# Weight streaming ring: deeper prefetch, with the low part of the float32r split written over the raw unit

A Trainium2 kernel in raw Bass, reviewed for correctness before it was run.

## The reference

~~~python
import jax, jax.numpy as jnp
from jax import lax
import numpy as np
D_MODEL = 1024
BATCH = 1
SEQ = 256
DEPTH = 2
N_MIXERS = 2
N_ATTN_LAYERS = (DEPTH + 1) // 2
N_HGRN_LAYERS = DEPTH // 2
DILATED_GROUPS = ((128, 1), (512, 4), (2048, 16))
N_GROUPS = len(DILATED_GROUPS)
ATTN_HEADS = 8
ATTN_HEAD_DIM = D_MODEL // ATTN_HEADS
ATTN_WIDTH = ATTN_HEADS * ATTN_HEAD_DIM
NUM_BUCKETS = 32
MAX_DISTANCE = 2048
HGRN_HEADS = 8
HGRN_KDIM = 128
HGRN_VDIM = D_MODEL // HGRN_HEADS
HGRN_FWD = HGRN_HEADS * HGRN_KDIM
HGRN_CHUNK = 64
FFN_HIDDEN = ((8 * D_MODEL // 3 + 255) // 256) * 256
RMS_EPS = 1e-6
kernel_name = "hybrid_dilated_attn_hgrn2_swiglu_adaln"
def rms_norm(x, gain, eps=RMS_EPS):
    xf = x.astype(jnp.float32)
    y = xf * lax.rsqrt(jnp.mean(xf * xf, axis=-1, keepdims=True) + eps)
    return (y * gain.astype(jnp.float32)).astype(x.dtype)
def t5_bucket(dist):
    n = np.asarray(dist, dtype=np.int64)
    max_exact = NUM_BUCKETS // 2
    large = max_exact + (np.log(np.maximum(n, 1) / max_exact)
                         / np.log(MAX_DISTANCE / max_exact)
                         * (NUM_BUCKETS - max_exact)).astype(np.int64)
    large = np.minimum(large, NUM_BUCKETS - 1)
    return np.where(n < max_exact, n, large).astype(np.int32)
def dilated_window_group(q, k, v, bias_j, window, dilation):
    B, S, H, Dh = q.shape
    d = dilation
    blk = window // dilation
    span = d * blk
    s_pad = -(-S // span) * span
    pad = s_pad - S
    if pad:
        padw = ((0, 0), (0, pad), (0, 0), (0, 0))
        q, k, v = jnp.pad(q, padw), jnp.pad(k, padw), jnp.pad(v, padw)
    L = s_pad // d
    nb = L // blk
    def to_sub(t):
        X = t.shape[-1]
        return t.reshape(B, L, d, H, X).transpose(0, 2, 1, 3, 4).reshape(B, d, nb, blk, H, X)
    def from_sub(t):
        X = t.shape[-1]
        return t.reshape(B, d, L, H, X).transpose(0, 2, 1, 3, 4).reshape(B, s_pad, H, X)[:, :S]
    qb, kb, vb = to_sub(q), to_sub(k), to_sub(v)
    def with_prev(t):
        prev = jnp.concatenate([jnp.zeros_like(t[:, :, :1]), t[:, :, :-1]], axis=2)
        return jnp.concatenate([prev, t], axis=3)
    kk, vv = with_prev(kb), with_prev(vb)
    qi = np.arange(blk)[:, None]
    ki = np.arange(2 * blk)[None, :]
    j = blk + qi - ki
    band = (j >= 0) & (j <= blk)
    mask = np.broadcast_to(band, (nb, blk, 2 * blk)).copy()
    mask[0, :, :blk] = False
    mask = jnp.asarray(mask.reshape(1, 1, nb, blk, 1, 2 * blk))
    bias = bias_j[np.clip(j, 0, blk)].transpose(0, 2, 1)
    s = jnp.einsum('brnqhd,brnkhd->brnqhk', qb, kk) * (Dh ** -0.5) + bias
    s = jnp.where(mask, s, -jnp.inf)
    m = jnp.max(s, axis=-1, keepdims=True)
    p = jnp.exp(s - m)
    l = jnp.sum(p, axis=-1, keepdims=True)
    o = jnp.einsum('brnqhk,brnkhd->brnqhd', p, vv) / l
    return from_sub(o), from_sub(m), from_sub(l)
def dilated_attention(h, w_qkv, w_out, q_gain, k_gain, rel_bias):
    B, S, _ = h.shape
    qkv = (h @ w_qkv).astype(jnp.float32).reshape(B, S, N_GROUPS, 3, ATTN_HEADS, ATTN_HEAD_DIM)
    outs, maxes, dens = [], [], []
    for g, (window, dil) in enumerate(DILATED_GROUPS):
        q = rms_norm(qkv[:, :, g, 0], q_gain[g])
        k = rms_norm(qkv[:, :, g, 1], k_gain[g])
        v = qkv[:, :, g, 2]
        steps = window // dil
        bucket = t5_bucket(np.arange(steps + 1) * dil)
        bias_j = rel_bias[bucket, g * ATTN_HEADS:(g + 1) * ATTN_HEADS].astype(jnp.float32)
        o, m, l = dilated_window_group(q, k, v, bias_j, window, dil)
        outs.append(o); maxes.append(m); dens.append(l)
    o = jnp.stack(outs)
    m = jnp.stack(maxes)
    l = jnp.stack(dens)
    wts = l * jnp.exp(m - jnp.max(m, axis=0, keepdims=True))
    out = jnp.sum(wts * o, axis=0) / jnp.sum(wts, axis=0)
    return out.reshape(B, S, ATTN_WIDTH).astype(h.dtype) @ w_out
def hgrn2_mixer(h, w_in, w_out, gnorm_gain, lower_bound):
    B, S, _ = h.shape
    proj = h @ w_in
    q, f, i, g = jnp.split(proj, [HGRN_FWD, 2 * HGRN_FWD, 2 * HGRN_FWD + D_MODEL], axis=-1)
    q = jax.nn.silu(q.astype(jnp.float32))
    lb = lower_bound.astype(jnp.float32)
    fg = lb + (1.0 - lb) * jax.nn.sigmoid(f.astype(jnp.float32))
    logf = jnp.log(fg)
    kin = 1.0 - fg
    nc = S // HGRN_CHUNK
    def chunk(t, dim):
        t = t.reshape(B, S, HGRN_HEADS, dim).transpose(0, 2, 1, 3)
        return jnp.moveaxis(t.reshape(B, HGRN_HEADS, nc, HGRN_CHUNK, dim), 2, 0)
    qc, kc, gc = chunk(q, HGRN_KDIM), chunk(kin, HGRN_KDIM), chunk(logf, HGRN_KDIM)
    vc = chunk(i.astype(jnp.float32), HGRN_VDIM)
    tri = jnp.asarray(np.tril(np.ones((HGRN_CHUNK, HGRN_CHUNK), dtype=bool))[None, None, :, :, None])
    def step(state, xs):
        qq, kq, vq, gq = xs
        G = jnp.cumsum(gq, axis=2)
        diff = G[:, :, :, None, :] - G[:, :, None, :, :]
        decay = jnp.exp(jnp.where(tri, diff, -jnp.inf))
        A = jnp.einsum('bhtk,bhsk,bhtsk->bhts', qq, kq, decay)
        o = jnp.einsum('bhts,bhsv->bhtv', A, vq) + jnp.einsum('bhtk,bhkv->bhtv', qq * jnp.exp(G), state)
        G_last = G[:, :, -1:, :]
        new_state = (jnp.exp(G_last[:, :, 0, :])[..., None] * state
                     + jnp.einsum('bhsk,bhsv->bhkv', kq * jnp.exp(G_last - G), vq))
        return new_state, o
    state0 = jnp.zeros((B, HGRN_HEADS, HGRN_KDIM, HGRN_VDIM), jnp.float32)
    _, o = lax.scan(step, state0, (qc, kc, vc, gc))
    o = jnp.moveaxis(o, 0, 2).reshape(B, HGRN_HEADS, S, HGRN_VDIM).transpose(0, 2, 1, 3)
    o = rms_norm(o, gnorm_gain).reshape(B, S, D_MODEL)
    o = o * jax.nn.silu(g.astype(jnp.float32))
    return o.astype(h.dtype) @ w_out
def swiglu(h, w1, w3, w2):
    return (jax.nn.silu(h @ w1) * (h @ w3)) @ w2
def setup_inputs(seed: int = 0) -> dict:
    key = jax.random.key(seed)
    ks = jax.random.split(key, 20)
    f32 = jnp.float32
    def nrm(k, shape, fan_in, mult=1.0):
        return jax.random.normal(k, shape, f32) * (mult * fan_in ** -0.5)
    def gain(k, shape):
        return 1.0 + 0.05 * jax.random.normal(k, shape, f32)
    return {
        "x": jax.random.normal(ks[0], (BATCH, SEQ, D_MODEL), f32),
        "c": jax.random.normal(ks[1], (BATCH, D_MODEL), f32),
        "rel_bias": 0.5 * jax.random.normal(ks[2], (NUM_BUCKETS, N_GROUPS * ATTN_HEADS), f32),
        "ada_w": nrm(ks[3], (DEPTH, D_MODEL, 6 * D_MODEL), D_MODEL, 0.5),
        "ada_b": 0.02 * jax.random.normal(ks[4], (DEPTH, 6 * D_MODEL), f32),
        "norm_mix": gain(ks[5], (DEPTH, D_MODEL)),
        "norm_ffn": gain(ks[6], (DEPTH, D_MODEL)),
        "attn_w_qkv": nrm(ks[7], (N_ATTN_LAYERS, D_MODEL, N_GROUPS * 3 * ATTN_WIDTH), D_MODEL),
        "attn_w_out": nrm(ks[8], (N_ATTN_LAYERS, ATTN_WIDTH, D_MODEL), ATTN_WIDTH),
        "attn_q_gain": gain(ks[9], (N_ATTN_LAYERS, N_GROUPS, ATTN_HEAD_DIM)),
        "attn_k_gain": gain(ks[10], (N_ATTN_LAYERS, N_GROUPS, ATTN_HEAD_DIM)),
        "hgrn_w_in": nrm(ks[11], (N_HGRN_LAYERS, D_MODEL, 2 * HGRN_FWD + 2 * D_MODEL), D_MODEL),
        "hgrn_w_out": nrm(ks[12], (N_HGRN_LAYERS, D_MODEL, D_MODEL), D_MODEL),
        "hgrn_gnorm": gain(ks[13], (N_HGRN_LAYERS, HGRN_VDIM)),
        "hgrn_lower_bounds": jax.random.normal(ks[14], (DEPTH, HGRN_FWD), f32),
        "ffn_w1": nrm(ks[15], (DEPTH, D_MODEL, FFN_HIDDEN), D_MODEL),
        "ffn_w3": nrm(ks[16], (DEPTH, D_MODEL, FFN_HIDDEN), D_MODEL),
        "ffn_w2": nrm(ks[17], (DEPTH, FFN_HIDDEN, D_MODEL), FFN_HIDDEN),
    }
def reference(x, c, rel_bias, ada_w, ada_b, norm_mix, norm_ffn, attn_w_qkv, attn_w_out,
              attn_q_gain, attn_k_gain, hgrn_w_in, hgrn_w_out, hgrn_gnorm, hgrn_lower_bounds,
              ffn_w1, ffn_w3, ffn_w2):
    p = jax.nn.softmax(hgrn_lower_bounds.astype(jnp.float32), axis=0)
    lbs = jnp.cumsum(p, axis=0) - p[0]
    c_act = jax.nn.silu(c)
    for i in range(DEPTH):
        mod = c_act @ ada_w[i] + ada_b[i]
        sh1, sc1, g1, sh2, sc2, g2 = jnp.split(mod[:, None, :], 6, axis=-1)
        h = rms_norm(x, norm_mix[i]) * (1.0 + sc1) + sh1
        a = i // N_MIXERS
        if i % N_MIXERS == 0:
            y = dilated_attention(h, attn_w_qkv[a], attn_w_out[a], attn_q_gain[a],
                                  attn_k_gain[a], rel_bias)
        else:
            y = hgrn2_mixer(h, hgrn_w_in[a], hgrn_w_out[a], hgrn_gnorm[a], lbs[i])
        x = x + g1 * y
        h = rms_norm(x, norm_ffn[i]) * (1.0 + sc2) + sh2
        x = x + g2 * swiglu(h, ffn_w1[i], ffn_w3[i], ffn_w2[i])
    return x
_drawn_inputs = setup_inputs
def setup_inputs(seed=0):
    import zlib
    import numpy as np
    out = dict(_drawn_inputs(seed))
    spreads = {}
    factors = {'norm_mix': 4.039,
     'attn_q_gain': 8.0,
     'attn_k_gain': 8.0,
     'hgrn_gnorm': 5.375,
     'hgrn_lower_bounds': 3.429,
     'norm_ffn': 3.932}
    for name, (base, spread) in spreads.items():
        noise = np.random.default_rng([zlib.crc32(name.encode()), seed]).standard_normal(out[name].shape)
        drawn = base * np.exp(spread * noise) if base else spread * noise
        out[name] = __import__('jax').numpy.asarray(drawn.astype(out[name].dtype))
    for name, factor in factors.items():
        out[name] = (out[name] * factor).astype(out[name].dtype)
    return out
~~~

## The kernel before

This version passed the check below.

Parts that the change does not touch are left out, as marked.

~~~python
from contextlib import ExitStack
import numpy as np
import concourse.bass as bass
from concourse import mybir
ALU = mybir.AluOpType
ACT = mybir.ActivationFunctionType
AX_X = mybir.AxisListType.X
F32 = mybir.dt.float32
F32R = mybir.dt.float32r
I32 = mybir.dt.int32
P = 128
SEQ = 256
D = 1024
KC = D // P
T = SEQ // P
HEADS = 8
GROUPS = ((128, 1), (512, 4), (2048, 16))
NG = len(GROUPS)
BUCKETS = 32
MAX_DISTANCE = 2048
F = ((8 * D // 3 + 255) // 256) * 256
FC = 256
NF = F // FC
EPS = 1e-6
MASKED = -1e30
UNIT = 2048
RAW = 3
SPL = 3
AHEAD = 2
PAIRS = HEADS // 2
QU = 9
ADA_COLS = D
FIRST = 8
ADA_RING = 2
ADA_BLOCKS = 6 * D // ADA_COLS
ADA_LATE = 2 * KC + PAIRS * QU + 4
LEVELS = 8
PRODUCTS = LEVELS + 2
M_OUT0 = PAIRS * QU
M_FFN0 = M_OUT0 + 4
M_IN = M_FFN0 + 3 * NF
M_OUT1 = M_IN + 16
M_FFN1 = M_OUT1 + 4
UNITS = M_FFN1 + 3 * NF
def distance_table():
    table = np.zeros((NG * BUCKETS + NG, 2 * P + P - 1), np.float32)
    exact = BUCKETS // 2
    for g, (window, dil) in enumerate(GROUPS):
        for i in range(table.shape[1]):
            dist = 2 * P - 1 - i
            if dist < 0 or dist > window or dist % dil:
                table[NG * BUCKETS + g, i] = 1.0
                continue
            large = exact + int(np.log(max(dist, 1) / exact) / np.log(MAX_DISTANCE / exact) * (BUCKETS - exact))
            table[g * BUCKETS + (dist if dist < exact else min(large, BUCKETS - 1)), i] = 1.0
    return table
def mask_rows():
    rows = np.zeros((NG, NG * HEADS), np.float32)
    for g in range(NG):
        rows[g, g * HEADS:(g + 1) * HEADS] = MASKED
    return rows
def pair_masks():
    masks = [np.eye(P, dtype=np.int32)]
    s = np.arange(P)[:, None]
    for level in range(1, LEVELS):
        h = gh(level)
        t = np.arange(P).reshape(-1, 2, h)[:, 1].reshape(1, -1)
        masks.append(((s // (2 * h) == t // (2 * h)) & (s % (2 * h) < h)).astype(np.int32))
    return np.concatenate(masks, axis=1)
def gh(level):
    return 1 << (level - 1)
def hybrid_trunk(nc, a, out):
    TABLE = 2 * P + P - 1
    GH = NG * HEADS
    with ExitStack() as ctx:
        def sb(name, shape, dt=F32):
            return ctx.enter_context(nc.sbuf_tensor(name, shape, dt))
        def sem(name):
            return ctx.enter_context(nc.semaphore(name))
        bank = [ctx.enter_context(nc.psum_tensor(f"bank{i}", [P, 512], F32)) for i in range(8)]
        raw = sb("raw", [P, RAW, UNIT])
        whi = sb("whi", [P, SPL, UNIT], F32R)
        wlo = sb("wlo", [P, SPL, UNIT], F32R)
        ada_w = sb("ada_w", [P, ADA_RING, ADA_COLS])
        acc = sb("acc", [P, 2, ADA_COLS])
        x = sb("x", [P, T, D])
        hT_hi = sb("hT_hi", [P, KC, SEQ], F32R)
        hT_lo = sb("hT_lo", [P, KC, SEQ], F32R)
        oT_hi = sb("oT_hi", [P, KC, SEQ], F32R)
        oT_lo = sb("oT_lo", [P, KC, SEQ], F32R)
        gate = sb("gate", [P, 2, D])
        ident = sb("ident", [P, P])
        ones = sb("ones", [P, P])
        rows = sb("rows", [64, P])
        cols = sb("cols", [P, 64])
        cact = sb("cact", [P, KC])
        mod_a = sb("mod_a", [P, 2, 2, KC])
        mod_b = sb("mod_b", [P, 2, 2, KC])
        lb = sb("lb", [P, 2, KC])
        lbd = sb("lbd", [P, KC])
        small = sb("small", [P, 64])
        eps = sb("eps", [P, 1])
        late_gate = sb("late_gate", [P, D])
        arena = sb("arena", [P, 14336])
        def part(at, shape):
            v = arena[:, at:at + int(np.prod(shape))]
            if len(shape) > 1:
                names = "abcd"[:len(shape)]
                v = v.rearrange(f"p ({' '.join(names)}) -> p {' '.join(names)}",
                                **{k: n for k, n in zip(names, shape)})
            return v
        hT = part(0, [KC, SEQ])
        xn = part(3072, [T, D])
        first_w = [part(at, [ADA_COLS]) for at in (0, 1024, 2048, 5120, 6144, 7168, 8192, 11264)]
        qT = part(0, [2, NG, 2 * SEQ])
        kT = part(3072, [2, NG, 2 * SEQ])
        vN = part(6144, [2, T, NG * 2 * P])
# ... lines 118 to 135 left out
        Am = part(12288, [3, 512])
        sq = sb("sq", [P, T, 512])
        masks = sb("masks", [P, (LEVELS + 1) * P // 2], I32)
        def hidT(v, n):
            return v[:, 2 * (n % 2):2 * (n % 2) + 2, :]
        scratch = nc.dram_tensor("bias_rows", (GH, TABLE), F32, kind="Internal").ap()
        raw_in = [sem(f"raw_in{i}") for i in range(RAW)]
        ada_in = [sem(f"ada_in{i}") for i in range(ADA_RING)]
        first_in = [sem(f"first_in{i}") for i in range(FIRST)]
        bias_in = [sem(f"bias_in{i}") for i in range(2)]
        names = """x_in rows_in masks_in rel_in tab_out out_done
            rounded split pe_unit
            pool_setup
            cols_t cols_s cact_s lbd_s lb_s
# ... lines 150 to 156 left out
            r_nat r_tr r_tev r_fg r_k r_ln r_G r_D r_E r_q r_mm r_A r_zero r_X r_o r_oev r_osq r_ored r_oln r_orstd
            r_on r_otr r_ohi r_olo""".split()
        s = {n: sem(n) for n in names}
        block = ctx.enter_context(nc.Block())
        def cols_of(w, c0, n, k0, nk):
            return w.rearrange("(k p) n -> p k n", p=P)[:, k0:k0 + nk, c0:c0 + n]
        def pieces(m):
            if m < M_OUT0:
# ... lines 165 to 186 left out
            if r < 2:
                return r, 0
            if r == 3 * NF - 1:
                return 2, NF - 1
            j, k = divmod(r + 1, 3)
            return (k, j) if k < 2 else (2, j - 1)
        def hidden_after(r):
            kind, j = ffn_step(r)
            return 0 if r == 2 else j + 1 if kind == 2 and j < NF - 1 else None
        need, came = [], [0] * RAW
        for m in range(UNITS):
            came[m % RAW] += 16 * len(pieces(m))
            need.append(came[m % RAW])
        def load_bias(sp, h):
            if h >= 2:
                sp.wait_ge(s["att_nm"], 2 * (h - 1))
            skewed = bass.AP(scratch.tensor, h * TABLE, [[1, P], [HEADS * TABLE, NG], [1, SEQ]])
            sp.dma_start(bias[:, h % 2], skewed).then_inc(bias_in[h % 2], 16)
        @block.sync
        def _(sp):
            sp.dma_start(x[:], a["x"][0].rearrange("(t p) d -> p t d", p=P)).then_inc(s["x_in"], 16)
            for n, (name, r0, nr) in enumerate(ROWS):
                src = a[name].rearrange(ROW_AP[name], d=P)
                sp.dma_start(rows[r0:r0 + nr, :], src).then_inc(s["rows_in"], 16)
            for g in range(NG):
                sp.wait_ge(s["pool_setup"], 4)
                sp.dma_start(rel3[g * BUCKETS:(g + 1) * BUCKETS, g * HEADS:(g + 1) * HEADS],
                             a["rel_bias"][:, g * HEADS:(g + 1) * HEADS]).then_inc(s["rel_in"], 16)
            sp.dma_start(rel3[NG * BUCKETS:, :], a["mask_rows"]).then_inc(s["rel_in"], 16)
            sp.dma_start(tabw, a["distance_table"]).then_inc(s["rel_in"], 16)
            for m in range(UNITS):
                if m == 0:
                    sp.wait_ge(s["ada_used"], KC)
                if m >= RAW:
                    sp.wait_ge(s["split"], m - RAW + 1)
                for src, nk, c0, n in pieces(m):
                    slot = raw[:, m % RAW, :].rearrange("p (k n) -> p k n", k=nk)
                    sp.dma_start(slot[:, :, c0:c0 + n], src).then_inc(raw_in[m % RAW], 16)
                if m == 2:
                    sp.dma_start(masks[:], a["pair_masks"]).then_inc(s["masks_in"], 16)
                    sp.wait_ge(s["tab_cp"], 1)
                    sp.dma_start(scratch, tabT).then_inc(s["tab_out"], 16)
                    sp.wait_ge(s["tab_out"], 16)
                    load_bias(sp, 0)
                    load_bias(sp, 1)
                for h in range(2, HEADS):
                    if m == QU * (h // 2 + 1) + 4 * (h % 2):
                        load_bias(sp, h)
            for t in range(T):
                sp.wait_ge(s["res"], 4 * 3 + 2 * (t + 1))
                sp.dma_start(out[0, t * P:(t + 1) * P, :], x[:, t]).then_inc(s["out_done"], 16)
            sp.wait_ge(s["out_done"], 16 * T)
        @block.gpsimd
        def _(pool):
            pool.memset(ident[:], 0.0).then_inc(s["pool_setup"], 1)
            pool.memset(ones[:], 1.0).then_inc(s["pool_setup"], 1)
            pool.memset(eps[:], EPS).then_inc(s["pool_setup"], 1)
            pool.memset(rel3, 0.0).then_inc(s["pool_setup"], 1)
            pool.wait_ge(s["pool_setup"], 1)
            pool.affine_select(out=ident[:], in_=ident[:], compare_op=ALU.not_equal, fill=1.0, base=0,
                               pattern=[[-1, P]], channel_multiplier=1).then_inc(s["pool_setup"], 1)
            for n in range(2 * ADA_BLOCKS * KC):
                layer, b, k = n // (ADA_BLOCKS * KC), n // KC % ADA_BLOCKS, n % KC
                if k == 0:
                    blk = ADA_BLOCKS * layer + b
                    if blk >= 2:
                        pool.wait_ge(s["ada_red"], tasks_until(blk - 2))
                        pool.memset(acc[:, blk % 2], 0.0).then_inc(s["ada_zero"], 1)
                    pool.wait_ge(s["ada_zero"], max(1, blk))
# ... lines 256 to 267 left out
            def rec_diff(half, level):
                E, G = rE[:, level % 2], rG[half]
# ... lines 270 to 272 left out
                if level < LEVELS:
                    h = gh(level)
                    v = lambda y: y.rearrange("p (b two h) -> p b two h", two=2, h=h)
                    mid = v(G)[:, :, 0, h - 1:h].to_broadcast([P, 1024 // (2 * h), h])
                    pool.tensor_tensor(v(E)[:, :, 0, :], mid, v(G)[:, :, 0, :], ALU.subtract)
                    i = pool.tensor_tensor(v(E)[:, :, 1, :], v(G)[:, :, 1, :], mid, ALU.subtract)
                else:
                    v = lambda y: y.rearrange("p (h t n) -> p h t n", t=2, n=P)
                    end = v(G)[:, :, 0, P - 1:P].to_broadcast([P, 4, P])
                    pool.tensor_tensor(v(E)[:, :, 0, :], end, v(G)[:, :, 0, :], ALU.subtract)
                    i = pool.tensor_copy(v(E)[:, :, 1, :], v(G)[:, :, 1, :])
                i.then_inc(s["r_D"], 1)
            for half in range(2):
                for level in range(1, LEVELS + 1):
                    rec_diff(half, level)
        PURE = PAIRS * QU
        def chunk_end(n):
            pr, c = divmod(n, 5)
            return pr * QU + (2 * c + 2 if c < 4 else 9)
        def blocks_of(qt):
            return [(g, kt) for g in range(NG) for kt in range(qt + 1)]
        LATE = 4 * (PAIRS - 1)
        def second(J):
            return J > LATE and J % 2 == 1
        def before(J):
            return J - 1 if J > LATE else J
        def probs(J):
            return (part(9216, [384]), part(9600, [384])) if second(J) else (prob, probT)
        def stat(J, i):
            c = (48 if second(J) else 24) + i
            return small[:, c:c + 1]
        def score_bank(J):
            return bank[6] if second(J) else bank[4]
        def out_bank(J):
            return bank[6][:, 384:512] if second(J) else bank[7][:, 0:P]
        @block.tensor
        def _(pe):
            def unit(m, lhs_hi, lhs_lo, nk, k0, n, dst, first, last, tiles=range(T), tile_done=None):
                sl = m % SPL
                w = [v[:, sl, :].rearrange("p (k n) -> p k n", k=nk) for v in (whi, wlo)]
                pe.wait_ge(s["split"], m + 1)
                for t in tiles:
                    for k in range(nk):
                        hi = lhs_hi[:, k0 + k, t * P:(t + 1) * P]
                        lo = lhs_lo[:, k0 + k, t * P:(t + 1) * P]
                        for c, d in enumerate(dst[t]):
                            cut = slice(c * 512, c * 512 + n)
                            for q, (l, r) in enumerate(((hi, w[0]), (hi, w[1]), (lo, w[0]))):
                                mm = nc.tensor.matmul(d[:, 0:n], l, r[:, k, cut],
                                                      start=first and k == 0 and q == 0,
                                                      stop=last and k == nk - 1 and q == 2)
                    if t == 0 and tile_done is not None:
                        mm.then_inc(s[tile_done], 1)
                if t == T - 1:
                    mm.then_inc(s["pe_unit"], 1)
            def norm_t(q, t):
                pe.wait_ge(s["xn_s"], 2 * q + t + 1)
                if q and t:
                    pe.wait_ge(s["ada_ev"], pv[1])
                for g in range(2):
                    for k in range(4):
                        c = (4 * g + k) * P
                        mm = nc.tensor.transpose(bank[4 + 2 * t + g][:, k * P:(k + 1) * P], xn[:, t, c:c + P], ident[:])
                    mm.then_inc(s["xn_tr"], 1)
            def first_units(q, m, dst):
                for t in range(T):
                    for j in range(2):
                        if q and (t, j) == (0, 1):
                            norm_t(q, 1)
                        pe.wait_ge(s["xn_lo"], 4 * q + 2 * t + j + 1)
                        unit(m + j, hT_hi, hT_lo, 4, 4 * j, 512, dst, j == 0, j == 1, tiles=(t,))
            pv = [0, 0]
            def reduce_task(r, b=7):
                blk, kind, half = TASKS[r]
# ... lines 347 to 370 left out
            def qkv_unit(m):
# ... lines 372 to 379 left out
                b = 2 * (n % 2)
                nk, w = (8, 256) if j == 8 else (4, 512)
                unit(m, hT_hi, hT_lo, nk, 0 if j == 8 else 4 * (j % 2), w, [[bank[b]], [bank[b + 1]]],
                     j % 2 == 0, j % 2 == 1 or j == 8)
            def qk_transposes(n, which):
# ... lines 385 to 428 left out
            def qkv_extra(m):
                pr, j = divmod(m, QU)
                if pr >= 1:
                    J = 4 * (pr - 1) + j // 2
# ... lines 433 to 447 left out
            Y = [[bank[0], bank[1]], [bank[2], bank[3]]]
# ... lines 449 to 616 left out
        def _(act):
            count = {}
            def copy(dst, src):
                return nc.scalar.activation(dst, src, ACT.Copy)
            def round_unit(m):
                if m >= UNITS:
                    return
                act.wait_ge(raw_in[m % RAW], need[m])
                if m >= SPL:
                    act.wait_ge(s["pe_unit"], m - SPL + 1)
                copy(whi[:, m % SPL, :], raw[:, m % RAW, :]).then_inc(s["rounded"], 1)
            def ada_row(r):
                blk, _, half = TASKS[r]
# ... lines 630 to 645 left out
                junk = part(2048, [D]) if q else sq[:, :, :].rearrange("p a b -> p (a b)")
                nc.scalar.activation(junk, x[:, t], ACT.Square, accum_out=small[:, t:t + 1]
                                     ).then_inc(s["xn_ssq"], 1)
                act.wait_ge(s["xn_ssq"], 2 * q + t + 1)
                rsqrt(small[:, 2 + t:3 + t], small[:, t:t + 1], "xn_ln", "xn_rstd", 2 * q + t, 1.0 / D)
            def norm_round(q, t):
                layer, sub = q // 2, q % 2
                cut = slice(t * P, (t + 1) * P)
                act.wait_ge(s["xn_tr"], 4 * q + 2 * t + 2)
                if q == 0:
                    act.wait_ge(s["xn_aff"], t + 1)
                    copy(hT_hi[:, 0:4, cut], hT[:, 0:4, cut]).then_inc(s["xn_hi"], 1)
                    act.wait_ge(s["ada_ev"], 3)
                for kc in range(4, KC):
                    i = nc.scalar.activation(hT[:, kc, cut], bank[5 + 2 * t][:, (kc - 4) * P:(kc - 3) * P],
                                             ACT.Identity, bias=mod_b[:, layer, sub, kc:kc + 1],
                                             scale=mod_a[:, layer, sub, kc:kc + 1])
                i.then_inc(s["xn_aff_s"], 1)
                if q:
                    act.wait_ge(s["xn_aff"], 2 * q + t + 1)
                    copy(hT_hi[:, 0:4, cut], hT[:, 0:4, cut]).then_inc(s["xn_hi"], 1)
                act.wait_ge(s["xn_aff_s"], 2 * q + t + 1)
                copy(hT_hi[:, 4:8, cut], hT[:, 4:8, cut]).then_inc(s["xn_hi"], 1)
            act.wait_ge(s["cols_s"], 1)
            nc.scalar.activation(cact[:], cols[:, 0:KC], ACT.Silu).then_inc(s["cact_s"], 1)
            act.wait_ge(s["lbd_s"], 1)
            nc.scalar.activation(lb[:, 0, :], lbd[:], ACT.Sigmoid).then_inc(s["lb_s"], 1)
            nc.scalar.preload_act_table_set("natural_log_exp_and_others")
            for t in range(T):
                norm_stats(0, t)
            round_unit(0)
            norm_round(0, 0)
            round_unit(1)
            norm_round(0, 1)
            def qk_square(n):
                act.wait_ge(s["pe_unit"], chunk_end(5 * (n // 3) + n % 3))
                if n:
                    act.wait_ge(s["qk_red"], n)
                b = 2 * ((5 * (n // 3) + n % 3) % 2)
                for t in range(T):
                    i = nc.scalar.activation(sq[:, t], bank[b + t][:], ACT.Square)
                i.then_inc(s["qk_sq"], 1)
            def qk_rsqrt(n):
                act.wait_ge(s["qk_red"], n + 1)
                if n:
                    act.wait_ge(s["qk_norm"], n)
                rsqrt(small[:, 16:24], small[:, 8:16], "qk_ln", "qk_rstd", n, 1.0 / P)
            def qk_evac(n, which):
                pr, g = divmod(n, 3)
                act.wait_ge(s["qk_tr"], 2 * n + which + 1)
                if pr >= 2:
                    act.wait_ge(s["att_s"], 4 * (pr - 1))
                view = lambda y: y.rearrange("p (b t) -> p b t", t=P)
                dst, src = view((qT, kT)[which][:, pr % 2, g, :]), view(bank[6][:])
                if which == 0:
                    src = src[:, :, ::-1]
                nc.scalar.activation(dst, src, ACT.Copy, scale=gains[:, which * NG + g:which * NG + g + 1]
                                     ).then_inc(s["qk_tev"], 1)
            def v_evac(pr, c):
                n = 5 * pr + 3 + c
                act.wait_ge(s["pe_unit"], chunk_end(n))
                if pr >= 2:
                    act.wait_ge(s["att_pv"], 4 * (pr - 1))
                b = 2 * (n % 2)
                for t in range(T):
                    i = copy(vN[:, pr % 2, t, 512:768], bank[b + t][:, 0:256]) if c else \
                        copy(vN[:, pr % 2, t, 0:512], bank[b + t][:])
                i.then_inc(s["v_ev"], 1)
            def att_exp(J):
# ... lines 715 to 732 left out
            def qkv_extra(m):
# ... lines 734 to 738 left out
                if pr >= 1:
                    J = 4 * (pr - 1) + j // 2
# ... lines 741 to 753 left out
            for m in range(PURE):
                round_unit(m + AHEAD)
                qkv_extra(m)
            round_unit(M_OUT0 + AHEAD)
            att_exp(LATE)
            att_exp(LATE + 1)
            round_unit(M_OUT0 + 1 + AHEAD)
            att_evac(LATE)
            att_evac(LATE + 1)
            att_out(LATE)
            att_out(LATE + 1)
            round_unit(M_OUT0 + 2 + AHEAD)
            att_exp(LATE + 2)
            att_exp(LATE + 3)
# ... lines 768 to 770 left out
            att_out(LATE + 3)
            round_unit(M_OUT0 + 3 + AHEAD)
            def ffn(f, base):
                norm_stats(2 * f + 1, 0)
# ... lines 775 to 782 left out
                for r in range(3 * NF):
                    kind, j = ffn_step(r)
                    round_unit(base + r + AHEAD)
                    if kind == 1:
                        n = NF * f + j
                        act.wait_ge(s["pe_unit"], base + r + 1)
                        if n:
                            act.wait_ge(s["f_hid"], n)
# ... lines 791 to 794 left out
                    if jt is not None:
                        n = NF * f + jt
                        act.wait_ge(s["f_tr"], n + 1)
                        if n >= 2:
                            act.wait_ge(s["pe_unit"], base_of(n - 2) + 1)
                        copy(hidT(oT_hi, n), bank[6][:].rearrange("p (k t) -> p k t", k=2)).then_inc(s["f_hi"], 1)
            ffn(0, M_FFN0)
# ... lines 802 to 847 left out
            def rec_chunk(c):
                act.wait_ge(s["pe_unit"], M_IN + 2 * c + 2)
                b = 2 * (c % 2)
                if c in (1, 3, 4):
# ... lines 852 to 866 left out
            for step in range(16):
# ... lines 868 to 871 left out
                for half, o in products_at(step):
                    if o >= 2:
                        rec_exp(half, o - 1)
                round_unit(M_IN + step + AHEAD)
                if step == 9:
                    rec_transposed(2)
                if step in (3, 9):
                    rec_log(step // 9)
                if step == 12:
                    rec_out(0)
                if step == 13:
                    rec_rsqrt(0)
                if step == 15:
                    for t in range(T):
                        rec_out_round(0, t)
                if step % 2:
                    rec_chunk(step // 2)
            rec_cross(1)
            round_unit(M_OUT1 + AHEAD)
            round_unit(M_OUT1 + 1 + AHEAD)
            rec_out(1)
            rec_rsqrt(1)
            for t in range(T):
                rec_out_round(1, t)
            round_unit(M_OUT1 + 2 + AHEAD)
            round_unit(M_OUT1 + 3 + AHEAD)
            ffn(1, M_FFN1)
        @block.vector
        def _(dve):
            def fp(v):
                return v.bitcast(F32)
            def split_unit(m):
                if m >= UNITS:
                    return
                dve.wait_ge(s["rounded"], m + 1)
                nc.vector.tensor_tensor(wlo[:, m % SPL, :], raw[:, m % RAW, :], fp(whi[:, m % SPL, :]), ALU.subtract
                                        ).then_inc(s["split"], 1)
            def ada_op(n):
                blk, k = divmod(n, KC)
                if n < 2 * KC:
                    w = first_w[n % FIRST]
                    dve.wait_ge(first_in[n % FIRST], 16 * (n // FIRST + 1))
                else:
                    w = ada_w[:, n % ADA_RING]
                    dve.wait_ge(ada_in[n % ADA_RING], 16 * ((n - 2 * KC) // ADA_RING + 1))
                if k == 0:
                    dve.wait_ge(s[f"adab_in{blk % 2}"], 16 * (blk // 2 + 1))
                if n < 2 * KC:
                    for half, signal in enumerate(("ada_half", "ada_used")):
                        if n:
                            dve.wait_ge(s[signal], n)
                        cut = slice(half * 512, (half + 1) * 512)
                        nc.vector.scalar_tensor_tensor(out=acc[:, blk % 2, cut], in0=w[:, cut],
                                                       scalar=cact[:, k:k + 1], in1=acc[:, blk % 2, cut],
                                                       op0=ALU.mult, op1=ALU.add).then_inc(s[signal], 1)
                    return
                dve.wait_ge(s["ada_used"], n)
                nc.vector.scalar_tensor_tensor(out=acc[:, blk % 2], in0=w, scalar=cact[:, k:k + 1],
                                               in1=acc[:, blk % 2], op0=ALU.mult, op1=ALU.add
                                               ).then_inc(s["ada_used"], 1)
            def ada_evac(r, b=7):
                blk, kind, half = TASKS[r]
                layer = blk // ADA_BLOCKS
                dve.wait_ge(s["ada_red"], r + 1)
                src = bank[b][:, 0:KC]
                if blk == 1:
                    c = half // P
                    i = scale_gain(layer, 0, bank[b][:, 0:kind], c, kind)
                    i.then_inc(s["ada_ev"], 1)
                    return
# ... lines 942 to 980 left out
            def norm_rest(q, t):
                for g in range(2):
                    dve.wait_ge(s["xn_hi"], 4 * q + 2 * t + g + 1)
                    v = lambda y: y[:, 4 * g:4 * g + 4, t * P:(t + 1) * P]
                    nc.vector.tensor_tensor(v(hT_lo), v(hT), fp(v(hT_hi)), ALU.subtract).then_inc(s["xn_lo"], 1)
            def boundary(q, last_unit):
                residual(q - 1, last_unit, range(3))
# ... lines 988 to 992 left out
                norm_rest(q, 0)
                split_unit(last_unit + AHEAD)
                norm_scale(q, 1)
                norm_affine(q, 1)
                norm_rest(q, 1)
            def residual(q, last_unit, blocks):
                g = gate[:, 0, :] if q % 2 == 0 else (gate[:, 1, :] if q == 1 else late_gate)
                for b in blocks:
# ... lines 1001 to 1003 left out
                    if b == 2:
                        dve.wait_ge(s["pe_unit"], last_unit + 1)
                    cut = slice(c * 512, (c + 1) * 512)
                    n = 4 * q + b
                    if n >= 2:
                        dve.wait_ge(s["res"], n - 1)
                    nc.vector.tensor_tensor(sq[:, b % 2], bank[b][:], g[:, cut], ALU.mult).then_inc(s["yres_t"], 1)
                    dve.wait_ge(s["yres_t"], n + 1)
                    nc.vector.tensor_tensor(x[:, t, cut], x[:, t, cut], sq[:, b % 2], ALU.add).then_inc(s["res"], 1)
            nc.vector.memset(acc[:], 0.0).then_inc(s["ada_zero"], 1)
            dve.wait_ge(s["cols_t"], 1)
            nc.vector.tensor_copy(cols[:, 0:NROWS], bank[0][:, 0:NROWS]).then_inc(s["cols_s"], 1)
            dve.wait_ge(s["cols_s"], 1)
            nc.vector.tensor_scalar(cols[:, GAIN0:GAIN0 + NG], cols[:, GAIN0:GAIN0 + NG], float(P) ** -0.5, None,
                                    ALU.mult).then_inc(s["cols_s"], 1)
            nc.vector.tensor_tensor(lbd[:], cols[:, LB0 + KC:LB0 + 2 * KC], cols[:, LB0:LB0 + KC], ALU.subtract
                                    ).then_inc(s["lbd_s"], 1)
            dve.wait_ge(s["lb_s"], 1)
            nc.vector.tensor_scalar(lb[:, 1, :], lb[:, 0, :], -1.0, 1.0, ALU.mult, ALU.add).then_inc(s["lbd_s"], 1)
            dve.wait_ge(s["cact_s"], 1)
            dve.wait_ge(s["ada_zero"], 1)
            for n in range(2 * KC):
                ada_op(n)
                if n == 1:
                    dve.wait_ge(s["tab_mm"], 1)
                    nc.vector.tensor_copy(tabT, bank[1][0:GH, 0:TABLE]).then_inc(s["tab_cp"], 1)
                if n in (4, 5):
                    norm_scale(0, n - 4)
                if n == 12:
                    ada_evac(0, 3)
            split_unit(0)
            ada_evac(1, 3)
            dve.wait_ge(s["ada_ev"], 2)
            norm_affine(0, 0)
            ada_evac(2, 2)
            norm_rest(0, 0)
            norm_affine(0, 1)
            split_unit(1)
            norm_rest(0, 1)
            def qk_reduce(n):
                dve.wait_ge(s["qk_sq"], n + 1)
                if n:
                    dve.wait_ge(s["qk_rstd"], n)
                nc.vector.tensor_reduce(small[:, 8:16], sq[:, :, :].rearrange("p t (h d) -> p (t h) d", d=P), AX_X,
                                        ALU.add).then_inc(s["qk_red"], 1)
            def qk_normalise(n):
                dve.wait_ge(s["qk_rstd"], n + 1)
                if n >= 2:
                    dve.wait_ge(s["qk_tr"], 2 * (n - 1))
                if n == 0:
                    dve.wait_ge(s["tab_out"], 16)
                refine(small[:, 16:24], small[:, 8:16], 8, 32, 1.0 / P)
                b = 2 * ((5 * (n // 3) + n % 3) % 2)
                for t in range(T):
                    r = small[:, 16 + 4 * t:20 + 4 * t].rearrange("p (h o) -> p h o", o=1).to_broadcast([P, 4, P])
                    i = nc.vector.tensor_tensor(qkn[:, n % 2, t * 512:(t + 1) * 512].rearrange("p (h d) -> p h d", d=P),
                                                bank[b + t][:].rearrange("p (h d) -> p h d", d=P), r, ALU.mult)
                i.then_inc(s["qk_norm"], 1)
            def att_max(J):
                h, qt = J // 2, 1 - J % 2
                dve.wait_ge(s["att_s"], J + 1)
                if J:
                    dve.wait_ge(s["att_tr"], before(J))
                dve.wait_ge(bias_in[h % 2], 16 * (h // 2 + 1))
                if qt:
                    nc.vector.tensor_tensor_reduce(prob[:, 0:512].rearrange("p (g k) -> p g k", g=2),
                                                   bank[4][:].rearrange("p (g k) -> p g k", g=2),
                                                   bias[:, h % 2, 0:2, :], 1.0, -3e38, ALU.add, ALU.max,
                                                   stat(J, 0))
                    nc.vector.tensor_tensor_reduce(prob[:, 512:768], bank[5][:, 0:256], bias[:, h % 2, 2, :], 1.0,
                                                   -3e38, ALU.add, ALU.max, stat(J, 1)).then_inc(s["att_m"], 1)
                    dve.wait_ge(s["att_m"], J + 1)
                    nc.vector.tensor_scalar(stat(J, 2), stat(J, 0), stat(J, 1), -1.0, ALU.max, ALU.mult
                                            ).then_inc(s["att_nm"], 1)
# ... lines 1078 to 1093 left out
            def att_out(J):
                h, qt = J // 2, 1 - J % 2
                dve.wait_ge(s["ot_hi"], J + 1)
                cut = slice(qt * P, (qt + 1) * P)
                nc.vector.tensor_tensor(oT_lo[:, h, cut], out_bank(J)[:, ::-1], fp(oT_hi[:, h, cut]), ALU.subtract
                                        ).then_inc(s["ot_ev"], 1)
            def qkv_extra(m):
                pr, j = divmod(m, QU)
                J = 4 * (pr - 1) + j // 2
# ... lines 1103 to 1114 left out
            for m in range(PURE):
                split_unit(m + AHEAD)
                qkv_extra(m)
                for r in tasks_at(m):
                    ada_evac(r)
            split_unit(M_OUT0 + AHEAD)
            for J in (LATE, LATE + 1):
                att_max(J)
            for J in (LATE, LATE + 1):
                att_normalise(J)
            split_unit(M_OUT0 + 1 + AHEAD)
            for n in range(2):
                ada_op(ADA_LATE - 4 + n)
# ... lines 1128 to 1131 left out
            for J in (LATE + 2, LATE + 3):
                att_normalise(J)
            split_unit(M_OUT0 + 2 + AHEAD)
            for n in range(2, 4):
                ada_op(ADA_LATE - 4 + n)
            for J in (LATE + 2, LATE + 3):
                att_out(J)
            def ffn(f, base):
                q = 2 * f + 1
                boundary(q, base - 1)
                for r in range(3 * NF):
                    kind, j = ffn_step(r)
                    if r < 3 * NF - 1:
                        split_unit(base + r + AHEAD)
                    if kind == 1:
                        n = NF * f + j
# ... lines 1148 to 1155 left out
                    if jt is not None:
                        n = NF * f + jt
                        dve.wait_ge(s["f_hi"], n + 1)
                        nc.vector.tensor_tensor(hidT(oT_lo, n), bank[6][:].rearrange("p (k t) -> p k t", k=2),
                                                fp(hidT(oT_hi, n)), ALU.subtract).then_inc(s["f_lo"], 1)
                    if f == 0:
                        rest = 2 * ADA_BLOCKS * KC - ADA_LATE
# ... lines 1163 to 1189 left out
            def rec_scale(half, level):
# ... lines 1191 to 1199 left out
                E = v(rE[:, level % 2])
                Z = v(rZ[:, level % 2])
# ... lines 1202 to 1240 left out
            def rec_out_rest(half, t):
                dve.wait_ge(s["r_ohi"], 2 * half + t + 1)
                cut = slice(t * P, (t + 1) * P)
                nc.vector.scalar_tensor_tensor(out=oT_lo[:, 4 * half:4 * half + 4, cut],
                                               in0=bank[6 + t][:].rearrange("p (h t) -> p h t", t=P),
                                               scalar=cols[:, GNORM0:GNORM0 + 1],
                                               in1=fp(oT_hi[:, 4 * half:4 * half + 4, cut]),
                                               op0=ALU.mult, op1=ALU.subtract).then_inc(s["r_olo"], 1)
            dve.wait_ge(s["masks_in"], 16)
            for step in range(16):
                scales = [(half, o - 1) for half, o in products_at(step) if o >= 2]
                takes = [(half, o) for half, o in products_at(step - 1) if o < PRODUCTS - 1]
                for n in range(2):
                    if n < len(takes):
                        rec_take(*takes[n])
                    if n < len(scales):
                        rec_scale(*scales[n])
                split_unit(M_IN + step + AHEAD)
                if step == 1:
                    ada_evac(len(TASKS) - 1)
# ... lines 1261 to 1269 left out
            for half, o in products_at(15):
                if o < PRODUCTS - 1:
                    rec_take(half, o)
            split_unit(M_OUT1 + AHEAD)
            split_unit(M_OUT1 + 1 + AHEAD)
            for t in range(T):
                rec_squares(1, t)
            for t in range(T):
                rec_gate(1, t)
            for t in range(T):
                rec_out_rest(1, t)
            split_unit(M_OUT1 + 2 + AHEAD)
            ffn(1, M_FFN1)
            residual(3, UNITS - 1, range(4))
ROWS = [("c", 0, 8), ("norm_mix", 8, 16), ("norm_ffn", 24, 16), ("attn_q_gain", 40, 3), ("attn_k_gain", 43, 3),
        ("hgrn_lower_bounds", 46, 16), ("hgrn_gnorm", 62, 1)]
ROW_AP = {"c": "a (k d) -> (a k) d", "norm_mix": "a (k d) -> (a k) d", "norm_ffn": "a (k d) -> (a k) d",
          "attn_q_gain": "a g d -> (a g) d", "attn_k_gain": "a g d -> (a g) d",
          "hgrn_lower_bounds": "a (k d) -> (a k) d", "hgrn_gnorm": "a d -> a d"}
NROWS = 63
NORM0, GAIN0, LB0, GNORM0 = 8, 40, 46, 62
TASKS = [(blk, kind, c0) for blk in range(2 * ADA_BLOCKS)
# ... lines 1292 to 1298 left out
AT_NORM = {1: (7, 8), 2: (14, 15)}
TRANSPOSED = (2, 4, 8, 10)
# ... lines 1301 to 1306 left out
_INS = ["x", "c", "rel_bias", "ada_w", "ada_b", "norm_mix", "norm_ffn", "attn_w_qkv", "attn_w_out", "attn_q_gain",
        "attn_k_gain", "hgrn_w_in", "hgrn_w_out", "hgrn_gnorm", "hgrn_lower_bounds", "ffn_w1", "ffn_w3", "ffn_w2"]
def kernel(**inputs):
# ... lines 1310 to 1317 left out
    for name, v in data.items():
        arrays[f"in_{name}_dram"] = v
        args[name] = nc.dram_tensor(f"in_{name}_dram", v.shape, _mybir.dt.from_np(v.dtype), kind="ExternalInput").ap()
    out = nc.dram_tensor("out_0_dram", (1, SEQ, D), F32, kind="ExternalOutput").ap()
# ... lines 1322 to 1325 left out
~~~

## The change

The change prefetches weight units further ahead without using more SBUF. The low part of each weight split is now written over the raw fp32 unit, so `raw` and `wlo` become two typed views of one five-slot ring, and the freed space gives `whi` a fourth slot. Rounding and splitting run three units ahead of the matmuls instead of two. A ring slot is refilled once TensorE has finished with it, because the slot now holds a matmul operand.

~~~diff
--- before.py
+++ after.py
@@ -23,11 +23,11 @@
 NF = F // FC
 EPS = 1e-6
 MASKED = -1e30
 UNIT = 2048
-RAW = 3
-SPL = 3
-AHEAD = 2
+RAW = 5
+SPL = 4
+AHEAD = 3
 PAIRS = HEADS // 2
 QU = 9
 ADA_COLS = D
 FIRST = 8
@@ -77,11 +77,13 @@
             return ctx.enter_context(nc.sbuf_tensor(name, shape, dt))
         def sem(name):
             return ctx.enter_context(nc.semaphore(name))
         bank = [ctx.enter_context(nc.psum_tensor(f"bank{i}", [P, 512], F32)) for i in range(8)]
-        raw = sb("raw", [P, RAW, UNIT])
+        ring_at = -(-nc.sbuf_base // 64) * 64
+        ring = sb("ring", [P, RAW * UNIT + 16])
+        raw = nc.alloc_sbuf_tensor_at("raw", [P, RAW, UNIT], F32, offset=ring_at)
+        wlo = nc.alloc_sbuf_tensor_at("wlo", [P, RAW, UNIT], F32R, offset=ring_at)
         whi = sb("whi", [P, SPL, UNIT], F32R)
-        wlo = sb("wlo", [P, SPL, UNIT], F32R)
         ada_w = sb("ada_w", [P, ADA_RING, ADA_COLS])
         acc = sb("acc", [P, 2, ADA_COLS])
         x = sb("x", [P, T, D])
         hT_hi = sb("hT_hi", [P, KC, SEQ], F32R)
@@ -217,9 +219,9 @@
             for m in range(UNITS):
                 if m == 0:
                     sp.wait_ge(s["ada_used"], KC)
                 if m >= RAW:
-                    sp.wait_ge(s["split"], m - RAW + 1)
+                    sp.wait_ge(s["pe_unit"], m - RAW + 1)
                 for src, nk, c0, n in pieces(m):
                     slot = raw[:, m % RAW, :].rearrange("p (k n) -> p k n", k=nk)
                     sp.dma_start(slot[:, :, c0:c0 + n], src).then_inc(raw_in[m % RAW], 16)
                 if m == 2:
@@ -307,10 +309,9 @@
             return bank[6][:, 384:512] if second(J) else bank[7][:, 0:P]
         @block.tensor
         def _(pe):
             def unit(m, lhs_hi, lhs_lo, nk, k0, n, dst, first, last, tiles=range(T), tile_done=None):
-                sl = m % SPL
-                w = [v[:, sl, :].rearrange("p (k n) -> p k n", k=nk) for v in (whi, wlo)]
+                w = [v.rearrange("p (k n) -> p k n", k=nk) for v in (whi[:, m % SPL, :], wlo[:, m % RAW, :])]
                 pe.wait_ge(s["split"], m + 1)
                 for t in tiles:
                     for k in range(nk):
                         hi = lhs_hi[:, k0 + k, t * P:(t + 1) * P]
@@ -676,8 +677,9 @@
             round_unit(0)
             norm_round(0, 0)
             round_unit(1)
             norm_round(0, 1)
+            round_unit(2)
             def qk_square(n):
                 act.wait_ge(s["pe_unit"], chunk_end(5 * (n // 3) + n % 3))
                 if n:
                     act.wait_ge(s["qk_red"], n)
@@ -903,9 +905,9 @@
             def split_unit(m):
                 if m >= UNITS:
                     return
                 dve.wait_ge(s["rounded"], m + 1)
-                nc.vector.tensor_tensor(wlo[:, m % SPL, :], raw[:, m % RAW, :], fp(whi[:, m % SPL, :]), ALU.subtract
+                nc.vector.tensor_tensor(wlo[:, m % RAW, :], raw[:, m % RAW, :], fp(whi[:, m % SPL, :]), ALU.subtract
                                         ).then_inc(s["split"], 1)
             def ada_op(n):
                 blk, k = divmod(n, KC)
                 if n < 2 * KC:
@@ -1039,8 +1041,9 @@
             norm_rest(0, 0)
             norm_affine(0, 1)
             split_unit(1)
             norm_rest(0, 1)
+            split_unit(2)
             def qk_reduce(n):
                 dve.wait_ge(s["qk_sq"], n + 1)
                 if n:
                     dve.wait_ge(s["qk_rstd"], n)
~~~

## The check

The check is the build for the chip, then a run in the instruction-level simulator with its race detector on. The run must end, and the outputs must be finite and agree with the reference within bounds. The ways it can end:

A. it passes
B. a data race: two accesses to the same memory (SBUF, PSUM or DRAM) that nothing orders, a PSUM bank conflict among them
C. a semaphore race: a wait that different increments can meet, or an increment or clear that is not ordered with a wait and can change what the wait sees
D. deadlock or hang: instructions wait on each other for ever, whether the build finds the cycle, the simulator stops, or the run times out
E. NaN or inf turns up in an output or on the way
F. wrong values: finite, but they differ from the reference by more than the check allows
G. a read of memory that was never written or still holds another tile's data, or an access out of bounds
H. the build refuses the kernel: no space, an operand or instruction that the hardware rules do not allow, or a check of the builder such as low-precision accumulation
I. the chip stops the program with an error

## The review, before the run

**Ring placement.** `ring_at` is `nc.sbuf_base` rounded up to 64, taken just before `ring` is allocated. `ring` has 16 spare floats (64 bytes).
- With a bump allocator, rounding shifts `raw` and `wlo` by less than 64 bytes. Their 40960 bytes therefore stay inside the reservation, ahead of `whi`.
- This depends on `sbuf_base` being the current allocation pointer and on `alloc_sbuf_tensor_at` accepting overlapping tensors. No shown line proves either, so this is the place that deserves the least trust.

**Space.** Three rings of 24 KiB become 40 KiB + 64 B + 32 KiB, a growth of 64 bytes. The visible tensors come to about 204.7 KiB per partition. The Trainium skill's SBUF page gives about 208 KiB usable.

**Ring slot, four parties.** DMA writes `raw[m%5]`, ScalarE reads it, VectorE reads it and writes `wlo[m%5]` over it, and TensorE reads `wlo[m%5]`.
- DMA to ScalarE: `act.wait_ge(raw_in[m % RAW], need[m])`. `need` is rebuilt from the new `RAW` and counts every piece at 16.
- ScalarE read before VectorE overwrite: `dve.wait_ge(s["rounded"], m + 1)`.
- VectorE to TensorE: `pe.wait_ge(s["split"], m + 1)`.
- TensorE to the next DMA: load m waits for `pe_unit` >= m-4, so unit m-5 is finished. This also covers the ScalarE and VectorE accesses of unit m-5, since TensorE waited for `split`. The old wait on `split` would now be too weak, and it was replaced.
- Units 3 and 4 load without a wait into fresh slots.

**In-place subtract.** `out` and `in0` have the same address, shape and step, with 4-byte elements. The Trainium skill's VectorE page gives fp32 `tensor_tensor` only the 1x mode, so no half-offset port order arises.

**`whi`, four slots.** `round_unit(m)` waits for `pe_unit` >= m-3, so unit m-4 is done. `unit` indexes `whi` by `m % SPL` and `wlo` by `m % RAW`, matching the writers.

**`pe_unit` order.** It increments after tile 1 only. `first_units` interleaves two units, but unit m still finishes tile 1 before unit m+1 does. A count of k therefore means units 0..k-1 are finished.

**Sequence of units.** ScalarE rounds 0, 1, 2, then 3..38 in the `PURE` loop, 39..42 around the output projection, then 43 onward. VectorE splits 0, 1, 2, then 3..38, then 39, 40, 41, with 42 in `boundary`. The new `round_unit(2)` and `split_unit(2)` fill the only gap left by AHEAD = 3. With UNITS = 126, the tail returns early on both engines.

**Deadlock.** AHEAD - SPL stays at -1. At step s, `round_unit(s+3)` still waits for `pe_unit` >= s, as `round_unit(s+2)` did. The load of s+3 needs only `pe_unit` >= s-1, so the new sync-queue wait is never the tighter one.

The other sync-queue waits are met in time:
- `tab_cp` is produced during VectorE's early adaLN work, long before unit 3 is rounded.
- `load_bias(2)` sits after unit 18 and needs `att_nm` >= 2, produced around steps 9 to 12. Unit 19 is wanted at step 16.
- `load_bias(6)` sits after unit 36 and needs 10, from around steps 27 to 30. Unit 37 is wanted at step 34.
- `load_bias(7)` sits after unit 40, whose load needs `pe_unit` >= 36, the end of the QKV units. Its `att_nm` >= 12 comes from J = 11, which runs during the fourth pair's QKV units. Neither depends on J = 14, which consumes that bias.

**Bias reuse.** It is guarded by `att_nm` >= 2(h-1), which covers every read of head h-2. It never relied on the removed `split` wait.

**Semaphores.** There are two more `raw_in`. A slot's next DMA is issued only after its earlier count was consumed, so increments of two loads cannot mix.

**Numerics.** The high and low values and the three products are unchanged. `wlo` is still produced with F32R output and has its own F32R tensor.

**Residual risk.** An omitted line could index `wlo` by `SPL`, but all weight matmuls shown go through `unit`.

Chances: A 87%, B 3%, C 1%, D 2%, E 0.5%, F 1.5%, G 1%, H 3.5%, I 0.5%.

Forecast: A

## The result

The version passed the check. It also gave the right result on a Trainium2 chip.

## An earlier try

An earlier version of this change read memory that it had not written, or went out of bounds:

~~~text
RuntimeError: Attempt to read data for sbuf tensor whi (id: 9) accessed memory that's uninitialized
~~~

From that version to this one:

~~~diff
--- before.py
+++ after.py
@@ -672,18 +672,19 @@
             act.wait_ge(s["lbd_s"], 1)
             nc.scalar.activation(lb[:, 0, :], lbd[:], ACT.Sigmoid).then_inc(s["lb_s"], 1)
             nc.scalar.preload_act_table_set("natural_log_exp_and_others")
             for t in range(T):
                 norm_stats(0, t)
             round_unit(0)
             norm_round(0, 0)
             round_unit(1)
             norm_round(0, 1)
+            round_unit(2)
             def qk_square(n):
                 act.wait_ge(s["pe_unit"], chunk_end(5 * (n // 3) + n % 3))
                 if n:
                     act.wait_ge(s["qk_red"], n)
                 b = 2 * ((5 * (n // 3) + n % 3) % 2)
                 for t in range(T):
                     i = nc.scalar.activation(sq[:, t], bank[b + t][:], ACT.Square)
                 i.then_inc(s["qk_sq"], 1)
             def qk_rsqrt(n):
@@ -1035,18 +1036,19 @@
             split_unit(0)
             ada_evac(1, 3)
             dve.wait_ge(s["ada_ev"], 2)
             norm_affine(0, 0)
             ada_evac(2, 2)
             norm_rest(0, 0)
             norm_affine(0, 1)
             split_unit(1)
             norm_rest(0, 1)
+            split_unit(2)
             def qk_reduce(n):
                 dve.wait_ge(s["qk_sq"], n + 1)
                 if n:
                     dve.wait_ge(s["qk_rstd"], n)
                 nc.vector.tensor_reduce(small[:, 8:16], sq[:, :, :].rearrange("p t (h d) -> p (t h) d", d=P), AX_X,
                                         ALU.add).then_inc(s["qk_red"], 1)
             def qk_normalise(n):
                 dve.wait_ge(s["qk_rstd"], n + 1)
                 if n >= 2:
~~~

## Which parts matter

Each of these was run through the same check:

- the change without its part at lines 27 to 29 (from `RAW = 3`) of the kernel before: failed with a data race ("RaceCondition: Single-core race (core 0) / WRITE(whi) without proper synchronization with prior op WRITE(whi) which is Activation instruction #23, but this WRITE is only synchronized with Activation instructions through #21. / Prior Instruction I-5189 : ACT Activation wait:S[raw_in2]>=32 out=[dt.float32r@whi_set+4096:[[6144, 128], [1, 2048]]] in=[dt.float32@raw_49_set+4096:[[6144, 128], [1, 2048]], 0, 1, 0] func=ActivationFunctionType.Copy  update:S[rounded]++1")
- the change without its part at lines 81 to 83 (from `raw = sb("raw", [P, RAW, UNIT])`) of the kernel before: was refused by the build ("AssertionError: ran out of SBUF while allocating tensor arena (dt.float32[128, 14336]); need 57344B, have 34240B (base=195104, top=229344) /   line 1323, in kernel: hybrid_trunk(nc, args, out) /   line 104, in hybrid_trunk: arena = sb("arena", [P, 14336])")
- the change without its part at lines 221 to 221 (from `sp.wait_ge(s["split"], m - RAW + 1)`) of the kernel before: failed with a data race ("RaceCondition: Single-core race (core 0) / WRITE(raw_49) without proper synchronization with prior op READ(wlo_50) which is PE instruction #36, but this WRITE is only synchronized with PE instructions through #26. The current op is SDMA packets on HWDGE queue of SP (qSPDynamicHW) engines 0,1,2,3,4,5,6,7,8,9,10,11,12,13,14,15 (#27 on engine 0). / Prior Instruction I-765 :  PE Matmult out=[dt.float32@bank0_set:[[512, 128], [1, 512]]] in=[dt.float32r@wlo_50_set:[[10240, 128], [1, 512]], dt.float32r@hT_hi_set:[[2048, 128], [1, 128]]] start_tensor_calc=False ")

## Why

**Slot refill.** A ring slot now holds a matmul operand after the split, so it is free only when TensorE has finished. The line is `sp.wait_ge(s["pe_unit"], m - RAW + 1)`: unit 5 waits for a count of 1, so unit 0 has left slot 0. `pe_unit` rises after tile 1 of each unit, and TensorE finishes units in order.

The old wait on `split` is met one stage too early. With that line left out, the run failed on a write to `raw_49` against a TensorE read of `wlo_50`. The printed read is at offset 0 of `wlo_50`, in slot 0, which fits unit 5's load overtaking the matmuls of unit 0. The report also shows that the race detector pairs the two tensors by address. The pass is therefore evidence about the overlaid bytes and not only about each name.

**Start of the pipeline.** The loops start at `round_unit(m + AHEAD)` and `split_unit(m + AHEAD)`. With AHEAD = 3 the first loop unit is 3, so units 0, 1 and 2 must be done before the loop on both engines.

The earlier try lacked unit 2 in both places. Splits of units 0, 1 and 3 bring `split` to 3, which satisfies TensorE's wait for unit 2. `whi` slot 2 had not been written: unit 6 is the next to use it, and it waits for `pe_unit` >= 3. The tool reported an uninitialised read of `whi`. It named no reader, so TensorE as the reader comes from this count.

The opposite slip is also shown. With the three constants back at 3, 3 and 2, unit 2 is rounded before the loop and again at m = 0. Neither rounding waits for `pe_unit`, because `m >= SPL` is false for unit 2. The run failed with two unordered writes of `whi`. The report prints the earlier one, a ScalarE copy at offset 4096, which is slot 2; that the later one is the second rounding of unit 2 is read from the code. That run tests the match between AHEAD and the prologue. It does not test ring depth by itself.

**Space.** The overlay is what makes the deeper rings fit. Separate tensors need 40960 + 32768 + 32768 bytes per partition. The overlay needs 40960 + 64 + 32768, which is 32704 less. With the old allocation lines the build stopped at `arena`, which needed 57344 bytes and had 34240.

**Accesses inside one slot.** ScalarE waits on `raw_in[m % RAW]` for all pieces of its unit. VectorE waits on `rounded` before it overwrites the raw words. TensorE waits on `split`. The subtract reads and writes the same 4-byte element positions. The Trainium skill's page on VectorE perf modes gives fp32 `tensor_tensor` only the 1x mode, so the two-port mode's half-way write order does not arise.

**`whi` with four slots.** ScalarE's guard, `act.wait_ge(s["pe_unit"], m - SPL + 1)`, makes `round_unit(s+3)` wait for `pe_unit` >= s. `round_unit(s+2)` with three slots waited for the same count, so the lead asks for no higher `pe_unit` count at the same step.

**Not settled.** No run removed the `rounded` wait or the `whi` guard, moved `ring_at`, or dropped the 16 spare floats. The need for the `rounded` wait and the `whi` guard is read from the code (not run). Whether the deeper prefetch is faster is not run here either.

## On a chip

The simulator pass leaves open whether the exact-overlap subtract and the refill of a shared slot hold under real engine and DMA timing. The stated correct result on a Trainium2 chip supports both for the run made. That the subtract runs in the 1x mode rests on the VectorE page cited above.

## The review in hindsight

The forecast was right. Two steps decided it. The refill analysis said "The old wait on `split` would now be too weak, and it was replaced", and the run without that line raced between the load and a TensorE read of `wlo`. The unit count said the new calls "fill the only gap left by AHEAD = 3", and the earlier try without them read unwritten `whi`.

The review named the overlapping allocation as the place deserving least trust and said no shown line proved it. That caution was fair before the run. The passing build settles acceptance, and the race report pairing `raw_49` with `wlo_50` shows the overlap was tracked. The space sum, a growth of 64 bytes, was also sound: the version built, and the build without the overlay ran out at `arena`. No real flaw stands out.

## What to carry to other kernels

When a result is written over its own input, check that the refill waits for every reader of the result as well as every reader of the input; here the wait on `split` raced and the wait on `pe_unit` did not. When a prefetch distance changes, list the units done before the loop and the first unit in the loop: a gap gave an uninitialised read and an overlap gave an unordered double write. A counting semaphore does not say which unit raised it, so a later unit's increment can satisfy the wait meant for a skipped one. Add up memory for the deeper rings with and without the overlay.
